# A change to a kernel

A Trainium2 kernel in raw Bass. Each change is traced through the code before it is run; then its result is given, and at the end why.

## The inputs

From the reference program:

~~~python
D_MODEL = 1024
BATCH = 1
SEQ = 256
DEPTH = 2
HEAD_DIM = 64
SB_HEADS = 8
FOX_HEADS = 8
DSA_HEADS = 8
DSA_KV_HEADS = 2
DSA_GROUP = DSA_HEADS // DSA_KV_HEADS
IDX_HEADS = 4
IDX_DIM = 64
BRANCH_WIDTH = SB_HEADS * HEAD_DIM
N_BRANCH = 3
D_FF = 4 * D_MODEL
ROPE_THETA = 500000.0
ROT_DIM = HEAD_DIM // 4
Q_BLOCK = 128
TOPK_MAX = 256
NORM_EPS = 1e-6
COL_SIZES = (
    SB_HEADS * HEAD_DIM, SB_HEADS * HEAD_DIM, SB_HEADS * HEAD_DIM,
    FOX_HEADS * HEAD_DIM, FOX_HEADS * HEAD_DIM, FOX_HEADS * HEAD_DIM,
    FOX_HEADS,
    DSA_HEADS * HEAD_DIM, DSA_KV_HEADS * HEAD_DIM, DSA_KV_HEADS * HEAD_DIM,
    IDX_HEADS * IDX_DIM, IDX_DIM, IDX_HEADS,
    N_BRANCH * D_MODEL,
)
COL_TOTAL = sum(COL_SIZES)
COL_SPLITS = tuple(sum(COL_SIZES[:i + 1]) for i in range(len(COL_SIZES) - 1))
N_MIXERS = 2
N_EVEN = (DEPTH + 1) // 2
N_ODD = DEPTH // 2
ALPHA = (2.0 * DEPTH) ** 0.25
BETA_INIT = (8.0 * DEPTH) ** -0.25
LN_EPS = 1e-5
GDN_K_HEADS = 4
GDN_V_HEADS = 8
def setup_inputs(seed=0):
    out = dict(first_inputs(seed))
    for name, value in second_inputs(seed + 1).items():
        if name != "x":
            out[name + "_2"] = value
    return out
def setup_inputs(seed=0):
    import zlib
    import numpy as np
    out = dict(_drawn_inputs(seed))
    spreads = {}
    factors = {'a_norm_w_2': 8.0, 'b_b_in_2': 4.734, 'b_sinks_2': 8.0, 'rel_bias_2': 2.714}
    for name, (base, spread) in spreads.items():
        noise = np.random.default_rng([zlib.crc32(name.encode()), seed]).standard_normal(out[name].shape)
        drawn = base * np.exp(spread * noise) if base else spread * noise
        out[name] = jnp.asarray(drawn.astype(out[name].dtype))
    for name, factor in factors.items():
        out[name] = (out[name] * factor).astype(out[name].dtype)
    return out
~~~

## The kernel

This version passes the check below. Parts that the changes do not touch are left out, as marked.

~~~python
from contextlib import ExitStack, contextmanager
import numpy as np
import concourse.bass as bass
from concourse import mybir
F32 = mybir.dt.float32
F32R = mybir.dt.float32r
I32 = mybir.dt.int32
U32 = mybir.dt.uint32
ALU = mybir.AluOpType
ACT = mybir.ActivationFunctionType
AX_X = mybir.AxisListType.X
P = 128
T = 256
NT = T // P
D = 1024
KC = D // P
DEPTH = 2
HD = 64
BW = 512
BANK = 512
SLOT = KC * BW
SLOTS = 6
# ... lines 23 to 29 stand in the diff
TAKEN = -3.4e38
DSA_TOPK = T // 4
ROPE_THETA, ROT = 500000.0, 16
ROPE_COLS = 8 + 640, 776, 1096
# ... lines 34 to 40 left out
SWA_HEADS, SWA_WINDOW = 16, 128
BUCKETS, MAX_DIST = 32, 128
# ... lines 43 to 49 left out
def constants():
# ... lines 51 to 67 left out
    bucket = np.where(dist < exact, dist, np.minimum(large, BUCKETS - 1))
# ... lines 69 to 73 left out
    at, cols = {}, 0
    for name, a in parts.items():
        at[name] = (cols, a.shape[1])
# ... lines 77 to 79 left out
class Core:
    def __init__(self, nc, ctx):
# ... lines 82 to 84 left out
        self.xT = self.sbuf("xT", [P, KC, T])
        self.banks = [ctx.enter_context(nc.psum_tensor(f"bank{i}", [P, BANK], F32)) for i in range(8)]
        self.scope, self.sems = ctx, []
    def sbuf(self, name, shape, dt=F32):
        return self.ctx.enter_context(self.nc.sbuf_tensor(name, shape, dt))[:]
    @contextmanager
    def weight_ring(self, name, slots):
        with self.nc.sbuf_tensor(f"{name}_ring", [P, slots, SLOT], F32) as ring:
# ... lines 93 to 95 left out
    def scratch(self, name, size=ARENA):
        with self.nc.sbuf_tensor(f"{name}_arena", [P, size], F32) as arena:
            self.arena = arena[:]
            yield
    def sem(self, name):
        s = self.scope.enter_context(self.nc.semaphore(name))
        self.sems.append(s)
        return s
    @contextmanager
    def semaphores(self):
        outer, self.sems = (self.scope, self.sems), []
        with ExitStack() as self.scope:
            yield self.sems
        self.scope, self.sems = outer
    def const(self, name):
        a, n = CONST_AT[name]
        return self.consts[:, a:a + n]
# ... lines 113 to 124 left out
class Weights:
    def __init__(self, core, tag, slots, plan):
        self.core, self.slots, self.plan = core, slots, plan
        self.landed = [core.sem(f"{tag}_landed{i}") for i in range(slots)]
        self.tile_used = core.sem(f"{tag}_tile_used")
    def tile(self, n, chunks, cols):
        return self.core.ring[:, n % self.slots, 0:chunks * cols].rearrange("p (c n) -> p c n", c=chunks)
    def load(self, sp, n):
        chunks, parts = self.plan[n]
        cols = sum(a.shape[2] for a in parts)
        at = 0
# ... lines 136 to 148 left out
    def wait(self, pe, n):
        before = sum(len(self.plan[i][1]) for i in range(n % self.slots, n + 1, self.slots))
        pe.wait_ge(self.landed[n % self.slots], 16 * before)
# ... lines 152 to 158 left out
        def _(sp):
            for s in sems:
                sp.sem_clear(s)
def row_broadcast(a):
    return a.rearrange("(o n) -> o n", o=1).broadcast_to([P, a.shape[0]])
class Affine:
    NAMES = ("final", "ln00", "ln01", "ln10", "ln11")
    def __init__(self, core, a):
        self.core = core
# ... lines 168 to 179 left out
    def fetch(self, sp, name):
        for i, source in enumerate(self.sources[name]):
            if source is not None:
                sp.dma_start(self.rows[:, i, :], row_broadcast(source)).then_inc(self.fetched, 16)
                self.count += 16
def norm_stage(core, tag, eps, gain, shift=None, natural=False, before=None, vectors=None):
    nc = core.nc
    y, at = core.part(0, NT, D)
    stats, at = core.part(at, NT, 12)
    mv, at = core.part(at, NT, 2)
    rstd, at = core.part(at, NT, 1)
# ... lines 191 to 204 left out
        def _(sp):
            if before is not None:
                before(sp)
# ... lines 208 to 268 left out
        def _(pool):
            if natural:
                natural_tile(pool, 0)
# ... lines 272 to 282 left out
def projection_stage(core, tag, w, jobs, before=None):
# ... lines 284 to 286 left out
    first, last = jobs[0][0], jobs[-1][0] + 1
    with nc.Block() as block:
        @block.sync
        def _(sp):
            if before is not None:
                before(sp)
            w.refill(sp, first, last)
        @block.tensor
        def _(pe):
            for n, (tile, form, cols, store) in enumerate(jobs):
# ... lines 297 to 316 left out
                mm.then_inc(w.tile_used, 1)
        @block.scalar
        def _(act):
            for n, (tile, form, cols, store) in enumerate(jobs):
                act.wait_ge(w.tile_used, tile + 1)
                store(act, 0, pair(core, n)[0]).then_inc(act_stored, 1)
        @block.vector
        def _(dve):
            for n, (tile, form, cols, store) in enumerate(jobs):
                dve.wait_ge(w.tile_used, tile + 1)
                store(dve, 1, pair(core, n)[1]).then_inc(dve_stored, 1)
# ... lines 328 to 333 left out
def keep_T(core, dst, factor=None):
# ... lines 335 to 339 left out
def keep_N(core, dst):
    def store(eng, half, bank):
        out = dst[:, half, :]
        return copy(eng, core, out, bank[:, 0:out.shape[1]])
    return store
def turn_stage(core, tag, src, dst, chunks, column=None):
    nc = core.nc
    turned = core.sem(f"{tag}_turned")
    act_stored = core.sem(f"{tag}_act_stored")
    dve_stored = core.sem(f"{tag}_dve_stored")
    column = column or (lambda t, c: src[:, t, c * P:(c + 1) * P])
    steps = [(n, range(2 * n, min(2 * n + 2, chunks))) for n in range(-(-chunks // 2))]
    with nc.Block() as block:
        @block.tensor
        def _(pe):
            for n, cs in steps:
# ... lines 356 to 362 left out
                mm.then_inc(turned, 1)
        def store(eng, n, cs):
            eng.wait_ge(turned, n + 1)
# ... lines 366 to 368 left out
        def _(act):
            for n, cs in steps[0::2]:
                store(act, n, cs).then_inc(act_stored, 1)
        @block.vector
        def _(dve):
            for n, cs in steps[1::2]:
                store(dve, n, cs).then_inc(dve_stored, 1)
class GateLogits:
    STEPS = 10
    def __init__(self, core, tag, w, first, out):
        self.core, self.w, self.first, self.out = core, w, first, out
        self.stored = core.sem(f"{tag}_logits_stored")
# ... lines 381 to 383 left out
    def step(self, pe, i):
        n = len(self.products)
        for half, t, c in self.products[n * i // self.STEPS:n * (i + 1) // self.STEPS]:
            if (t, c) == (0, 0):
                self.w.wait(pe, self.first + half)
            if half and c == 0:
                pe.wait_ge(self.stored, t + 1)
            mm = pe.matmul(self.core.banks[6 + t][:], self.core.xT[:, c, t * P:(t + 1) * P],
                           self.w.tile(self.first + half, KC, BW)[:, c, :], start=(c == 0), stop=(c == KC - 1))
            if (t, c) == (NT - 1, KC - 1):
                mm.then_inc(self.w.tile_used, 1)
    def store(self, dve, half):
        dve.wait_ge(self.w.tile_used, self.first + half + 1)
        for t in range(NT):
# ... lines 398 to 405 stand in the diff
    total, at = core.part(at, heads, NT)
    extra, at = core.part(at, heads, NT)
    s = {n: core.sem(f"{tag}_{n}") for n in ("scores", "masked", "sunk", "negated", "probs", "turned", "copied",
# ... lines 409 to 413 left out
    edges = (0, P), (P, TRI)
    with nc.Block() as block:
        @block.sync
        def _(sp):
            if logits is not None:
# ... lines 419 to 425 stand in the diff
                        pe.wait_ge(s["masked"], h - 1)
                    bank = core.banks[h % 2]
                    for t, (a, b) in enumerate(edges):
                        mm = pe.matmul(bank[:, a:b], q(h)[:, t * P:(t + 1) * P], k(h)[:, 0:b - a],
                                       start=True, stop=(bias is None))
# ... lines 431 to 448 stand in the diff
                    w = pT[:, h % 2, :]
                    pe.matmul(obank[0][g][:, c:c + HD], w[:, 0:P], v(h, 0), start=True, stop=True)
                    pe.matmul(obank[1][g][:, c:c + HD], w[:, P:2 * P], v(h, 0), start=True, stop=False)
                    pe.matmul(obank[1][g][:, c:c + HD], w[:, 2 * P:TRI], v(h, 1), start=False,
                              stop=True).then_inc(s["summed"], 1)
        @block.vector
# ... lines 455 to 470 stand in the diff
                    if sink is not None:
                        dve.tensor_scalar(top[:, h, :], top[:, h, :], sink[:, h:h + 1], None,
# ... lines 473 to 479 stand in the diff
                        dve.wait_ge(s["summed"], h - 1)
                    dve.tensor_copy(pT[:, h % 2, :], core.banks[2 + h % 2][:, 0:TRI]).then_inc(s["copied"], 1)
            if logits is not None:
                logits.store(dve, 1)
            if sink is not None:
                dve.wait_ge(s["sink_exp"], heads)
                dve.tensor_tensor(total, total, extra, ALU.add).then_inc(s["added"], 1)
                dve.wait_ge(s["added"], 1)
            dve.wait_ge(s["probs"], heads)
            dve.reciprocal(total, total).then_inc(s["inverse"], 1)
            dve.wait_ge(s["inverse"], 1)
            dve.wait_ge(s["summed"], heads)
            for t in range(NT):
                for g in range(heads // per_bank):
                    hs = slice(g * per_bank, (g + 1) * per_bank)
                    dve.tensor_tensor(out[:, t, g * BANK:(g + 1) * BANK].rearrange("p (h d) -> p h d", d=HD),
                                      obank[t][g][:].rearrange("p (h d) -> p h d", d=HD),
                                      total[:, hs, t:t + 1].broadcast_to([P, per_bank, HD]), ALU.mult)
        @block.scalar
# ... lines 499 to 512 stand in the diff
    nc = core.nc
    z, at = core.part(at, 2, TRI)
    small, at = core.part(at, 2, TRI)
    sp_, at = core.part(at, 2, TRI)
    w, at = core.part(at, 2, TRI)
    s = {n: core.sem(f"{tag}_{n}") for n in ("scores", "kept", "minus_abs", "exp", "log", "soft", "soft_masked",
# ... lines 519 to 524 left out
    with nc.Block() as block:
        @block.sync
        def _(sp):
            logits.refill(sp)
# ... lines 529 to 592 left out
        def _(act):
            for i in range(H + 1):
                h = i
                if h < H:
# ... lines 597 to 599 left out
                    act.copy(z[:, h % 2, :], core.banks[h % 2][:, 0:TRI]).then_inc(s["kept"], 1)
                    act.wait_ge(s["minus_abs"], h + 1)
                    act.activation(small[:, h % 2, :], small[:, h % 2, :], ACT.Exp).then_inc(s["exp"], 1)
                    act.wait_ge(s["exp"], h + 1)
                    act.activation(small[:, h % 2, :], small[:, h % 2, :], ACT.Ln, bias=1.0).then_inc(s["log"], 1)
# ... lines 605 to 645 left out
        def _(act):
            act.wait_ge(s["step"], 2)
            act.activation(e, e, ACT.Exp).then_inc(s["exp"], 1)
            act.wait_ge(s["exp"], 1)
            act.activation(e, e, ACT.Ln, bias=1.0).then_inc(s["log"], 1)
        @block.tensor
        def _(pe):
            pe.wait_ge(s["soft"], 1)
            bank = core.banks[0]
            pe.matmul(bank[0:8, 0:P], u2[:, 0, :], core.const("le"), start=True, stop=True)
            pe.matmul(bank[0:8, P:T], u2[:, 0, :], core.const("ones"), start=True, stop=False)
            pe.matmul(bank[0:8, P:T], u2[:, 1, :], core.const("le"), start=False, stop=True).then_inc(s["sums"], 1)
def angles_stage(core, positions, cos, sin, tmp):
    nc = core.nc
    s = {n: core.sem(f"angle_{n}") for n in ("loaded", "step", "done")}
# ... lines 661 to 667 left out
        def _(sp):
            sp.dma_start(pos, positions.rearrange("o (t p) -> p (o t)", p=P), allow_slow_non_contiguous=True)\
              .then_inc(s["loaded"], 16)
# ... lines 671 to 691 left out
        def _(act):
            act.wait_ge(s["done"], 1)
            act.activation(sin, sin, ACT.Sin)
            act.activation(cos, cos, ACT.Sin)
# ... lines 696 to 698 left out
    half = ROT // 2
# ... lines 700 to 722 left out
        def _(act):
            act.wait_ge(s["rotated"], 2 * NT)
            for t in range(NT):
                act.mul(flat[:, t, 0:512], proj[:, t, 8:520], HD ** -0.5)
                act.copy(flat[:, t, 768:1024], proj[:, t, 776:1032])
# ... lines 728 to 736 left out
def indexer_stage(core, tag, at, cT, wi, mask):
    nc = core.nc
    relu, at = core.part(at, 2, TRI)
    score, at = core.part(at, TRI)
    best, at = core.part(at, NT, 8)
    w, at = core.part(at, NT, 4)
    s = {n: core.sem(f"{tag}_{n}") for n in ("scaled", "dots", "relu", "added", "causal", "best", "taken", "chosen")}
    HI = 4
    edges = (0, P), (P, TRI)
    with nc.Block() as block:
        @block.tensor
        def _(pe):
            for h in range(HI):
                r = slice(HD * (h % 2), HD * (h % 2) + HD)
                for t, (a, b) in enumerate(edges):
                    mm = pe.matmul(core.banks[h][:, a:b], cT[r, 6 + h // 2, t * P:(t + 1) * P], cT[r, 8, 0:b - a],
                                   start=True, stop=True)
                mm.then_inc(s["dots"], 1)
        @block.scalar
        def _(act):
            for h in range(HI):
                act.wait_ge(s["dots"], h + 1)
                if h >= 2:
                    act.wait_ge(s["added"], NT * (h - 1))
                act.activation(relu[:, h % 2, :], core.banks[h][:, 0:TRI], ACT.Relu, scale=HD ** -0.5)\
                   .then_inc(s["relu"], 1)
# ... lines 763 to 802 left out
    prod, at = core.part(at, 4, BANK)
# ... lines 804 to 807 left out
        def _(sp):
            w.refill(sp, first, first + NB)
# ... lines 810 to 826 left out
        def _(act):
            for b in range(NB):
                for n in range(4):
                    act.activation(logits[b][:, n, :], logits[b][:, n, :], ACT.Sigmoid).then_inc(s["sigmoid"], 1)
# ... lines 831 to 851 left out
def output_stage(core, tag, w, first, yT, alpha=None):
# ... lines 853 to 856 left out
        def _(sp):
            w.refill(sp, first, first + 2)
# ... lines 859 to 869 left out
        def _(dve):
            for half in range(2):
                dve.wait_ge(w.tile_used, first + half + 1)
                for t in range(NT):
                    xs = core.x[:, t, half * BANK:(half + 1) * BANK]
                    add_to_x(dve, xs, core.banks[2 * half + t][:], alpha)
# ... lines 876 to 879 left out
def mlp_stage(core, tag, w, first, steps, gated, alpha=None, before=None):
# ... lines 881 to 894 left out
    with ExitStack() as memory:
        def sbuf(name, shape, dt):
            return memory.enter_context(nc.sbuf_tensor(f"{tag}_{name}", shape, dt))[:]
# ... lines 898 to 901 left out
        def raw(u):
# ... lines 903 to 1038 left out
def layer(core, a, w, i):
    vectors = core.sem("layer_vectors")
    def first_loads(sp):
        for k, name in enumerate(("g_mix", "g_mlp")):
            sp.dma_start(core.affine.layer[:, k, :], a[name][i].rearrange("(p k) -> p k", k=KC)).then_inc(vectors, 16)
        sp.dma_start(core.b_forget, row_broadcast(a["b_forget"][i])).then_inc(vectors, 16)
        w.fill(sp)
    with core.scratch("mixer", MIXER_ARENA), core.nc.sbuf_tensor("cproj", [P, NT, C_COLS], F32) as cproj:
        core.cproj = cproj[:]
        norm_stage(core, "mix_norm", RMS_EPS, core.affine.layer[:, 0, :], before=first_loads,
                   vectors=(vectors, 48))
        brT = [None] * 3
        at = 0
        for b in range(3):
            brT[b], at = core.part(at, BW // P, T)
        br, at = core.part(at, NT, BW)
        qT, at = core.part(at, 4, T)
        kT, at = core.part(at, 4, T)
        v, at = core.part(at, NT, BW)
        logits = [core.part(MIXER_ARENA - (2 - b) * 4 * BANK, 4, BANK)[0] for b in range(2)]
# ... lines 1059 to 1072 left out
        softmax_stage(core, "forget", at2, 8, head_rows(qT), head_rows(kT),
                      lambda h, j: v[:, j, h * HD:(h + 1) * HD], lambda h, t: core.const("neg")[:, P * t:P + 2 * P * t], br,
                      bias=(lambda h: core.const("ident")[0:8, h:h + 1].broadcast_to([8, P]), cum[0:8, :]),
                      logits=GateLogits(core, "forget", w, 11, logits[1]))
        turn_stage(core, "b_turn", br, brT[1], BW // P)
        at = 3 * (BW // P) * T + NT * BW
        flat, end = core.part(at, NT, 9 * P)
        tmp, end = core.part(end, 320)
        rope_stage(core, "rope", core.cproj, flat, core.cos, core.sin, tmp)
        cT, end = core.part(end, 9, T)
        turn_stage(core, "c_fold", flat, cT, 9)
# ... lines 1084 to 1090 stand in the diff
        turn_stage(core, "c_turn", br, brT[2], BW // P)
        y, at = core.part(at + TRI + 4 * BANK, NT, D)
        gate_stage(core, "gate", at, w, 15, brT, logits, y)
        turn_stage(core, "y_turn", y, core.xT, KC, lambda t, c: y[:, t, c::KC])
# ... lines 1095 to 1097 left out
    tidy(core, core.sems)
# ... lines 1099 to 1113 left out
def start_stage(core, a):
    loaded = core.sem("start_loaded")
    with core.nc.Block() as block:
        @block.sync
        def _(sp):
            sp.dma_start(core.consts[:], a["consts"]).then_inc(loaded, 16)
# ... lines 1120 to 1125 stand in the diff
    with core.nc.Block() as block:
        @block.sync
        def _(sp):
            sp.dma_start(out.rearrange("o (t p) d -> p (o t) d", p=P), core.x[:]).then_inc(stored, 16)
            sp.wait_ge(stored, 16)
def build(nc, a, out, until=9, part=None):
    ctx = ExitStack()
    with ctx:
        core = Core(nc, ctx)
        core.cos = core.sbuf("cos", [P, NT, ROT // 2])
        core.sin = core.sbuf("sin", [P, NT, ROT // 2])
        core.b_forget = core.sbuf("b_forget", [P, 8])
# ... lines 1138 to 1144 stand in the diff
        with core.weight_ring("dense", SLOTS):
            if until != 2:
                with core.semaphores():
                    first = Weights(core, "layer", SLOTS, None)
# ... lines 1149 to 1155 left out
        if until > 1 and part is None:
            with core.weight_ring("moe", MOE_SLOTS), core.scratch("moe", MOE_ARENA):
                moe_stages(core, a)
                norm_stage(core, "ln11", LN_EPS, core.affine.gain[:, 4, :], core.affine.shift[:, 4, :], natural=True)
        end_stage(core, out)
def gdn_stages(core, a, w, more):
    nc = core.nc
    free = {"slot0": core.ring[:, 0, :], "slots3-5": core.ring[:, 3:SLOTS, :].rearrange("p a b -> p (a b)"),
            "more": more}
    at = {name: 0 for name in free}
    def extra(*shape, where="slots3-5"):
        n = int(np.prod(shape))
        assert at[where] + n <= free[where].shape[1]
        v = free[where][:, at[where]:at[where] + n]
        at[where] += n
        if len(shape) == 2:
            v = v.rearrange("p (a b) -> p a b", a=shape[0])
        if len(shape) == 3:
            v = v.rearrange("p (a b c) -> p a b c", a=shape[0], b=shape[1])
        return v
    raw, end = core.part(0, 16, PAD + T)
    z, end = core.part(end, NT, D)
    ba, end = core.part(end, NT, 16)
    conv = extra(16, T, where="slot0")
# ... lines 1180 to 1190 stand in the diff
    kv, raw_end = core.part(0, NT, 12, P)
    order = [(b // 12, b % 12) for b in range(24)]
    turn_stage(core, "kv_turn", None, kv.rearrange("p t c d -> p (t c d)").rearrange("p (a b) -> p a b", b=T), 12,
# ... lines 1194 to 1200 left out
    kdec, end2 = core.part(end2, 8, P)
    qd, end2 = core.part(end2, 8, P)
    o, end2 = core.part(end2, NT, D)
    assert raw_end <= 16 * (PAD + T)
    beta = ba[:, :, 0:8]
    gdn_decay_stage(core, a, ba, beta, g, kv, kbg, kdec)
    AT, S, TT, qkT, kb = extra(16, P), extra(16, P), extra(16, P), extra(16, P), extra(16, P)
    W, B, DT = extra(4, 4, P), extra(4, 4, P, where="more"), extra(4, 4, P, where="more")
    gdn_scores_stage(core, conv, beta, g, kb, qd, DT, AT, qkT)
    gdn_inverse_stage(core, AT, S, TT, W, B)
    vn, vn1 = kb, W.rearrange("p a b c -> p (a b) c")
    gdn_scan_stage(core, S, qkT, kv, kbg, kdec, qd, kb[:, 0:8, :], kb[:, 8:16, :], TT[:, 0:8, :], TT[:, 8:16, :], o)
    gdn_out_stage(core, a, o, z, sqo=AT.rearrange("p a b -> p (a b)"), st=core.part(end2, 16)[0],
# ... lines 1214 to 1220 stand in the diff
        @block.sync
        def _(sp):
            sp.dma_start(wload[0:CONV * 16, :], a["a_conv_w_2"][0].rearrange("j (c p) -> (j c) p", p=P))\
              .then_inc(s["loaded"], 16)
        @block.tensor
        def _(pe):
# ... lines 1227 to 1232 stand in the diff
            dve.wait_ge(s["padded"], 1)
            dve.wait_ge(s["turned"], 1)
            dve.tensor_copy(wconv, core.banks[0][:, 0:CONV * 16]).then_inc(s["taps"], 1)
            dve.wait_ge(s["taps"], 1)
            n = 0
            for group in range(4):
                for j in range(CONV):
                    for c in range(4 * group, 4 * group + 4):
# ... lines 1241 to 1243 left out
                        else:
                            dve.wait_ge(s["tap"], n - 3)
                            op = dve.scalar_tensor_tensor(out=conv[:, c, :], in0=raw[:, c, j:j + T], scalar=tap,
                                                          in1=conv[:, c, :], op0=ALU.mult, op1=ALU.add)
                        op.then_inc(s["tap"], 1)
                        n += 1
# ... lines 1250 to 1258 stand in the diff
    nc = core.nc
    s = {n: core.sem(f"qknorm_{n}") for n in ("squares", "sums", "shifted", "root", "inverse")}
    with nc.Block() as block:
        @block.gpsimd
        def _(pool):
            for c in range(8):
                pool.tensor_tensor(sq[:, c, :], conv[:, c, :], conv[:, c, :], ALU.mult).then_inc(s["squares"], 1)
        @block.tensor
        def _(pe):
            for n in range(4):
                pe.wait_ge(s["squares"], 2 * (n + 1))
                pe.matmul(core.banks[n][:], core.const("ones"), sq[:, 2 * n:2 * n + 2, :].rearrange("p a b -> p (a b)"),
                          start=True, stop=True).then_inc(s["sums"], 1)
# ... lines 1272 to 1286 left out
        def _(act):
            for n in range(4):
                act.wait_ge(s["shifted"], n + 1)
                v = rn[:, 2 * n:2 * n + 2, :]
                act.activation(v, v, ACT.Sqrt).then_inc(s["root"], 1)
def gdn_decay_stage(core, a, ba, beta, g, kv, kbg, kdec):
    nc = core.nc
    s = {n: core.sem(f"gdecay_{n}") for n in ("loaded", "exp", "step", "log", "g", "sums", "exps")}
    u = ba[:, :, 8:16]
    with nc.Block() as block:
        @block.sync
        def _(sp):
            sp.dma_start(g["alog"], row_broadcast(a["a_a_log_2"][0])).then_inc(s["loaded"], 16)
            sp.dma_start(g["dt"], row_broadcast(a["a_dt_bias_2"][0])).then_inc(s["loaded"], 16)
        @block.scalar
        def _(act):
            act.wait_ge(s["loaded"], 32)
            act.activation(g["alog"], g["alog"], ACT.Exp).then_inc(s["exp"], 1)
            act.wait_ge(s["step"], 2)
            act.activation(g["minus"], g["minus"], ACT.Exp).then_inc(s["exp"], 1)
            act.wait_ge(s["exp"], 2)
            act.activation(g["minus"], g["minus"], ACT.Ln, bias=1.0).then_inc(s["log"], 1)
            act.wait_ge(s["exps"], 1)
            act.activation(g["eg"], g["gc"], ACT.Exp).then_inc(s["exp"], 1)
            act.activation(g["dec"], g["dec"], ACT.Exp).then_inc(s["exp"], 1)
        @block.vector
        def _(dve):
# ... lines 1314 to 1318 left out
            dve.wait_ge(s["loaded"], 32)
            then(dve.tensor_tensor(u, u, g["dt"].rearrange("p (o h) -> p o h", o=1).broadcast_to([P, NT, 8]), ALU.add))
            then(dve.scalar_tensor_tensor(out=g["minus"], in0=u, scalar=-1.0, in1=u, op0=ALU.mult, op1=ALU.min))
# ... lines 1322 to 1342 left out
        def _(pe):
            pe.wait_ge(s["g"], 1)
            gs = g["g"].rearrange("p t h -> p (t h)")
            pe.matmul(core.banks[0][:, 0:16], core.const("le"), gs, start=True, stop=True)
            pe.matmul(core.banks[0][:, 16:24], core.const("ones"), gs[:, 0:8], start=True, stop=True)\
              .then_inc(s["sums"], 1)
def gdn_scores_stage(core, conv, beta, g, kb, qd, DT, AT, qkT):
    nc = core.nc
    s = {n: core.sem(f"gscore_{n}") for n in ("rows", "diff", "decay", "kb", "qd_exp", "dots", "AT", "qk")}
# ... lines 1352 to 1441 left out
        def _(pool):
            for k in range(LEVELS):
                for n in range(4):
                    if k >= 1:
                        pool.wait_ge(s["S0"], n + 1) if k == 1 else pool.wait_ge(s["W_dots"], 4 * (k - 2) + n + 1)
                    pool.tensor_tensor(B[:, n, :, :], AT[:, grp[n], :], each(k), ALU.mult).then_inc(s["masked"], 1)
# ... lines 1448 to 1495 left out
                dve.tensor_tensor(S[:, grp[n], :], core.const("ident").rearrange("p (o m) -> p o m", o=1)
                                  .broadcast_to([P, 4, P]), B[:, n, :, :], ALU.subtract).then_inc(s["S0"], 1)
# ... lines 1498 to 1510 left out
def gdn_scan_stage(core, S, qkT, kv, kbg, kdec, qd, vn0, vn1, state, wT, o):
# ... lines 1512 to 1515 left out
    with nc.Block() as block:
        @block.tensor
        def _(pe):
            def per_head(bank, g, products, sem):
# ... lines 1520 to 1524 left out
                mm.then_inc(s[sem], 1)
# ... lines 1526 to 1558 left out
        def _(act):
            for g in range(2):
                act.wait_ge(s["w"], g + 1)
                act.mul(flat(wT[:, 4 * g:4 * g + 4, :]), core.banks[2 + g][:], -1.0).then_inc(s["wT"], 1)
# ... lines 1563 to 1565 left out
def gdn_out_stage(core, a, o, z, sqo, st, nw):
    nc = core.nc
    s = {n: core.sem(f"gout_{n}") for n in ("loaded", "square", "sum", "mean", "root", "inverse", "step", "gated")}
# ... lines 1569 to 1571 left out
    with nc.Block() as block:
        @block.sync
        def _(sp):
            sp.dma_start(nw, row_broadcast(a["a_norm_w_2"][0])).then_inc(s["loaded"], 16)
        @block.gpsimd
        def _(pool):
            pool.wait_ge(s["loaded"], 16)
            for t in range(NT):
                pool.wait_ge(s["square"], t + 1)
                v = z[:, t, :].rearrange("p (h d) -> p h d", d=P)
                pool.tensor_tensor(v, v, nwb, ALU.mult).then_inc(s["gated"], 1)
        @block.scalar
        def _(act):
            for t in range(NT):
                act.activation(sqo[:, t * D:(t + 1) * D], o[:, t, :], ACT.Square).then_inc(s["square"], 1)
            act.wait_ge(s["mean"], 1)
            act.activation(st, st, ACT.Sqrt).then_inc(s["root"], 1)
# ... lines 1589 to 1604 left out
                dve.wait_ge(s["gated"], t + 1)
                dve.tensor_tensor(o[:, t, :], o[:, t, :], z[:, t, :], ALU.mult)
class Band:
# ... lines 1608 to 1648 stand in the diff
          .then_inc(self.sems["back"], 16)
def swa_stages(core, a, w, first):
    qT, at = core.part(0, 8, T)
    kT, at = core.part(at, 2, T)
    v, at = core.part(at, NT, P)
    bias, at = core.part(at, SWA_HEADS, T)
    out, at = core.part(at, NT, D)
    bq, bk, bv, sink = core.band.bq, core.band.bk, core.band.bv, core.band.sink
    def fetch(sp):
        core.band.fetch(sp, bias)
        core.affine.fetch(sp, "ln10")
# ... lines 1660 to 1679 left out
    softmax_stage(core, "swa", at, SWA_HEADS, lambda h: qT[HD * (h % 2):HD * (h % 2) + HD, h // 2, :],
# ... lines 1681 to 1683 left out
                  ready=(core.band.sems["back"], 16))
    turn_stage(core, "swa_turn", out, core.xT, KC, lambda t, c: out[:, t, c::KC])
    output_stage(core, "swa_out", w, first + 3, core.xT, ALPHA)
def router_stage(core, a, r, acc, fill):
    nc = core.nc
    s = {n: core.sem(f"route_{n}") for n in ("loaded", "logits", "step", "exp", "chosen", "ranks")}
    lg, top, oh, sel = r["logits"], r["top"], r["onehot"], r["sel"]
    with nc.Block() as block:
        @block.sync
        def _(sp):
            sp.dma_start(r["w"], rows(a["moe_router_2"][0], KC)).then_inc(s["loaded"], 16)
            fill(sp)
        @block.tensor
        def _(pe):
            pe.wait_ge(s["loaded"], 16)
# ... lines 1699 to 1702 left out
            mm.then_inc(s["logits"], 1)
# ... lines 1704 to 1712 left out
        def _(act):
            for t in range(NT):
                act.mul(acc[:, t, :], core.x[:, t, :], ALPHA)
            act.wait_ge(s["exp"], 1)
            act.activation(r["e"], r["e"], ACT.Exp).then_inc(s["exp"], 1)
        @block.vector
        def _(dve):
# ... lines 1720 to 1724 left out
            dve.wait_ge(s["logits"], 1)
# ... lines 1726 to 1740 left out
                    then(dve.tensor_scalar(r["part"][:, t, i, :], oh[:, t, i, :], weight[:, t:t + 1], None, ALU.mult))
# ... lines 1742 to 1754 left out
                then(dve.tensor_scalar(r["more"], r["busiest"], float(n * CAP), None, ALU.is_gt))
# ... lines 1756 to 1776 left out
        mm = pe.transpose(core.banks[6][0:CAP, t * P:(t + 1) * P], r["weigh"][:, t, :], core.const("ident"))
# ... lines 1778 to 1786 left out
    for half in range(2):
        mm = pe.matmul(banks[half][:], r["weightT_before"][:, t, :], r["ye"][:, half * BANK:(half + 1) * BANK],
                       start=True, stop=True)
# ... lines 1790 to 1799 left out
def expert_stage(core, w, e, following, r, acc):
# ... lines 1801 to 1804 left out
    s = r["sems"]
# ... lines 1806 to 1814 left out
    def raw(u):
        n, kind, i, part = units[u]
# ... lines 1817 to 1826 left out
        def _(sp):
            for n in range(n_tiles):
                sp.wait_ge(s["weight_low"], tile_end[n] + 1)
                if n + w.slots < len(w.plan):
                    w.load(sp, n + w.slots)
# ... lines 1832 to 1946 left out
        def _(sp):
            for x in s.values():
                sp.sem_clear(x)
            for slot in range(w.slots):
                used = sum(len(w.plan[n][1]) for n in range(slot, n_tiles, w.slots))
                sp.sem_inc(w.landed[slot], -16 * used)
def round_start_stage(core, r):
    s = r["sems"]
    with core.nc.Block() as block:
        @block.tensor
        def _(pe):
            turn_weights(pe, core, r, s)
            pe.wait_ge(s["weightT"], 1)
            gather(pe, core, r, s)
        @block.vector
        def _(dve):
            choose(dve, r, 0, s)
            round_off_x(dve, core, r, s)
        @block.scalar
        def _(act):
            act.wait_ge(s["weigh_turned"], 1)
            act.copy(r["weightT"].rearrange("p a b -> p (a b)"), core.banks[6][:, 0:NT * P]).then_inc(s["weightT"], 1)
            act.wait_ge(s["gathered"], 1)
            round_x(act, core, r, s)
        @block.gpsimd
        def _(pool):
            pool.memset(r["weightT_before"], 0.0)
            pool.memset(r["ye"], 0.0)
    tidy(core, s.values())
def round_end_stage(core, r, acc):
    s = r["sems"]
    with core.nc.Block() as block:
        @block.tensor
        def _(pe):
            for t in range(NT):
                spread(pe, core, r, t, core.banks[2 * t:2 * t + 2]).then_inc(s["spread"], 1)
        @block.vector
        def _(dve):
            for t in range(NT):
                dve.wait_ge(s["spread"], t + 1)
                for half in range(2):
                    v = acc[:, t, half * BANK:(half + 1) * BANK]
                    dve.tensor_tensor(v, v, core.banks[2 * t + half][:], ALU.add)
        @block.gpsimd
        def _(pool):
            pool.tensor_scalar(r["rank"], r["rank"], float(-CAP), None, ALU.add)
    tidy(core, s.values())
def moe_stages(core, a):
    nc = core.nc
    at = 0
    r = {"slot": core.const("slot")}
    acc, at = core.part(at, NT, D)
    for name, shape in (("w", (KC, E)), ("logits", (NT, E)), ("top", (NT, 8)), ("index", (NT, 8)), ("indexf", (NT, 8)),
                        ("onehot", (NT, 2, E)), ("part", (NT, 2, E)), ("sel", (NT, E)), ("gates", (NT, E)),
                        ("rank", (NT, E)), ("e", (NT,)), ("p", (NT,)), ("busiest", (1,)), ("count", (1,)),
                        ("more", (1,)), ("rounds", (1,)),
                        ("pick", (NT, CAP)), ("weigh", (NT, CAP)), ("weightT", (NT, P)), ("weightT_before", (NT, P)),
                        ("ye", (D,)), ("sg", (2, FB))):
# ... lines 2005 to 2011 left out
    s = r["sems"] = {n: core.sem(f"moe_{n}") for n in (
# ... lines 2013 to 2017 left out
        for name, shape in (("high", [P, UNITS, SLOT // 2]), ("low", [P, UNITS, SLOT // 2]), ("xh", [P, KC, CAP]),
                            ("xl", [P, KC, CAP]), ("hh", [P, 2, 2, CAP]), ("hl", [P, 2, 2, CAP])):
# ... lines 2020 to 2030 left out
        def _(sp):
            for n in range(w.slots):
                sp.wait_ge(w.landed[n], 16 * len(w.plan[n][1]))
        @block.vector
        def _(dve):
            dve.tensor_copy(core.x[:, 0, :], acc[:, 0, :])
        @block.scalar
        def _(act):
            act.copy(core.x[:, 1, :], acc[:, 1, :])
def second_block(core, a, part=None, until=9):
    with core.semaphores():
        gdn = Weights(core, "gdn", SLOTS, None)
# ... lines 2043 to 2048 stand in the diff
        d = a["ffn_w_down_2"][0]
        mid.plan = mlp_plan(FFN_DIM // FB, lambda n: (KC, [g[:, :, n * FB:(n + 1) * FB], u[:, :, n * FB:(n + 1) * FB]]),
                            lambda n: (2, [rows_by_chunk(d[n * FB:(n + 1) * FB, :])]))
        swa_first = len(mid.plan)
        b_in, b_out = rows(a["b_w_in_2"][0], KC), rows(a["b_w_out_2"][0], KC)
        q_dim = SWA_HEADS * HD
# ... lines 2055 to 2064 left out
                def _(sp):
                    gdn.fill(sp)
        with core.scratch("gdn", 14848), core.nc.sbuf_tensor("gdn_more", [P, SLOT], F32) as more:
# ... lines 2068 to 2071 left out
        mlp_stage(core, "ffn", mid, 0, FFN_DIM // FB, gated=True, alpha=ALPHA,
                  before=lambda sp: core.affine.fetch(sp, "ln01"))
# ... lines 2074 to 2081 left out
        tidy(core, core.sems)
# ... lines 2083 to 2096 left out
~~~

## The check

Each version is built for the chip and then run in the instruction-level simulator with its race detector on. The run must end, and the outputs must be finite and agree with the reference within bounds. A version can fail by a data race, a semaphore race, a deadlock, NaN or inf, wrong values, a read of memory that it has not written, or a refusal by the build. The simulator fills memory that was never written with NaN and refuses most reads of bytes that still belong to an earlier tile.

## Change 1, to the kernel above

~~~diff
--- before.py
+++ after.py
@@ -23,7 +23,7 @@
 MOE_SLOTS = 4
 ARENA = 15232
 MOE_ARENA = 6400
-MIXER_ARENA = 15616
+MIXER_ARENA = 16256
 TRI = 3 * P
 NEG = -1.0e30
 MASKED = -3.0e38
@@ -398,8 +398,8 @@
             dve.tensor_copy(self.out[:, 2 * half + t, :], self.core.banks[6 + t][:]).then_inc(self.stored, 1)
 def softmax_stage(core, tag, at, heads, q, k, v, mask, out, bias=None, sink=None, ready=None, logits=None):
     nc = core.nc
-    z, at = core.part(at, 2, TRI)
-    p, at = core.part(at, 2, TRI)
+    z, at = core.part(at, 3, TRI)
+    p, at = core.part(at, 3, TRI)
     pT, at = core.part(at, 2, TRI)
     top, at = core.part(at, heads, NT)
     minus, at = core.part(at, heads, NT)
@@ -419,7 +419,7 @@
                 logits.refill(sp)
         @block.tensor
         def _(pe):
-            for i in range(heads + 2):
+            for i in range(heads + 3):
                 h = i
                 if h < heads:
                     if h >= 2:
@@ -431,18 +431,18 @@
                         if bias is not None:
                             mm = pe.matmul(bank[:, a:b], bias_lhs(h), bias_rhs[:, 0:b - a], start=False, stop=True)
                     mm.then_inc(s["scores"], 1)
-                if logits is not None:
+                if logits is not None and i < logits.STEPS:
                     logits.step(pe, i)
-                h = i - 1
+                h = i - 2
                 if 0 <= h < heads:
                     pe.wait_ge(s["probs"], h + 1)
                     if h >= 2:
                         pe.wait_ge(s["copied"], h - 1)
                     for j in range(3):
                         mm = pe.transpose(core.banks[2 + h % 2][:, j * P:(j + 1) * P],
-                                          p[:, h % 2, j * P:(j + 1) * P], core.const("ident"))
+                                          p[:, h % 3, j * P:(j + 1) * P], core.const("ident"))
                     mm.then_inc(s["turned"], 1)
-                h = i - 2
+                h = i - 3
                 if h >= 0:
                     pe.wait_ge(s["copied"], h + 1)
                     g, c = h // per_bank, (h % per_bank) * HD
@@ -455,16 +455,16 @@
         def _(dve):
             if ready is not None:
                 dve.wait_ge(*ready)
-            for i in range(heads + 2):
+            for i in range(heads + 3):
                 h = i
                 if logits is not None and i == logits.STEPS // 2:
                     logits.store(dve, 0)
                 if h < heads:
                     dve.wait_ge(s["scores"], h + 1)
-                    if h >= 2:
-                        dve.wait_ge(s["probs"], h - 1)
+                    if h >= 3:
+                        dve.wait_ge(s["probs"], h - 2)
                     for t, (a, b) in enumerate(edges):
-                        op = dve.tensor_tensor_reduce(z[:, h % 2, a:b], core.banks[h % 2][:, a:b], mask(h, t),
+                        op = dve.tensor_tensor_reduce(z[:, h % 3, a:b], core.banks[h % 2][:, a:b], mask(h, t),
                                                       1.0, -3.0e38, ALU.add, ALU.max, top[:, h, t:t + 1])
                     op.then_inc(s["masked"], 1)
                     dve.wait_ge(s["masked"], h + 1)
@@ -473,7 +473,7 @@
                                           ALU.max).then_inc(s["sunk"], 1)
                         dve.wait_ge(s["sunk"], h + 1)
                     dve.tensor_scalar(minus[:, h, :], top[:, h, :], -1.0, None, ALU.mult).then_inc(s["negated"], 1)
-                h = i - 2
+                h = i - 3
                 if h >= 0:
                     dve.wait_ge(s["turned"], h + 1)
                     if h >= 2:
@@ -499,14 +499,14 @@
         def _(act):
             for h in range(heads):
                 act.wait_ge(s["negated"], h + 1)
-                if h >= 2:
-                    act.wait_ge(s["turned"], h - 1)
+                if h >= 3:
+                    act.wait_ge(s["turned"], h - 2)
                 if sink is not None:
                     for t in range(NT):
                         op = act.activation(extra[:, h, t:t + 1], sink[:, h:h + 1], ACT.Exp, bias=minus[:, h, t:t + 1])
                     op.then_inc(s["sink_exp"], 1)
                 for t, (a, b) in enumerate(edges):
-                    op = act.activation(p[:, h % 2, a:b], z[:, h % 2, a:b], ACT.Exp, bias=minus[:, h, t:t + 1],
+                    op = act.activation(p[:, h % 3, a:b], z[:, h % 3, a:b], ACT.Exp, bias=minus[:, h, t:t + 1],
                                         accum_out=total[:, h, t:t + 1])
                 op.then_inc(s["probs"], 1)
 def stick_stage(core, tag, at, qT, kT, v, out, logits):
@@ -1084,7 +1084,7 @@
         mask, free = core.part(at, TRI)
         indexer_stage(core, "index", free, cT, core.cproj[:, :, 1096:1100], mask)
         logits.append(core.part(at + TRI, 4, BANK)[0])
-        assert at + TRI + 4 * BANK <= at + NT * 9 * P + 320 and end + 6 * TRI + 8 * 8 <= MIXER_ARENA - 8 * BANK
+        assert at + TRI + 4 * BANK <= at + NT * 9 * P + 320 and end + 8 * TRI + 8 * 8 <= MIXER_ARENA - 8 * BANK
         softmax_stage(core, "sparse", end, 8, head_rows(cT), head_rows(cT, lambda h: 4 + h // 4),
                       lambda h, j: core.cproj[:, j, 648 + HD * (h // 4):648 + HD * (h // 4) + HD],
                       lambda h, t: mask[:, P * t:P + 2 * P * t], br, logits=GateLogits(core, "sparse", w, 13, logits[2]))
@@ -1120,6 +1120,7 @@
             sp.dma_start(core.x[:], a["x"].rearrange("o (t p) d -> p (o t) d", p=P)).then_inc(loaded, 16)
             core.affine.load_columns(sp, a, loaded)
             core.affine.fetch(sp, "final")
+            core.band.load(sp)
             sp.wait_ge(loaded, 16 * 5)
 def end_stage(core, out):
     stored = core.sem("end_stored")
@@ -1138,7 +1139,6 @@
         core.affine = Affine(core, a)
         core.band = Band(core, a)
         start_stage(core, a)
-        core.band.prepare()
         with core.scratch("start"):
             tmp, _ = core.part(0, 36)
             angles_stage(core, a["positions"], core.cos, core.sin, tmp)
@@ -1180,11 +1180,11 @@
     def keep_raw(c0):
         return keep_T(core, raw[:, c0:c0 + 4, PAD:PAD + T])
     projection_stage(core, "gdn_proj", w, [(c, "T", BW, keep_raw(4 * c)) for c in range(4)]
-                     + [(4 + h, "N", BW, keep_N(core, z[:, :, h * BW:(h + 1) * BW])) for h in range(2)]
-                     + [(6, "N", 16, keep_N(core, ba))], before=lambda sp: core.affine.fetch(sp, "ln00"))
+                     + [(4, "N", 16, keep_N(core, ba))], before=lambda sp: core.affine.fetch(sp, "ln00"))
     wconv, end2 = core.part(end, CONV * 16)
     wload, end2 = core.part(end2, P)
-    conv_stage(core, a, raw, conv, wload, wconv, z, ba)
+    conv_stage(core, a, w, 5, raw, conv, wload, wconv, z, ba)
+    core.band.prepare_stage()
     sq, end2 = core.part(end, 8, T)
     rn, end2 = core.part(end2, 8, T)
     qk_norm_stage(core, conv, sq, rn)
@@ -1214,7 +1214,7 @@
                   nw=core.part(end2 + 16, P)[0])
     turn_stage(core, "gdn_turn", o, core.xT, KC, lambda t, c: o[:, t, c::KC])
     output_stage(core, "gdn_out", w, 7, core.xT, ALPHA)
-def conv_stage(core, a, raw, conv, wload, wconv, z, ba):
+def conv_stage(core, a, w, first, raw, conv, wload, wconv, z, ba):
     nc = core.nc
     s = {n: core.sem(f"conv_{n}") for n in ("loaded", "turned", "taps", "padded", "tap", "silu")}
     with nc.Block() as block:
@@ -1227,6 +1227,13 @@
             pe.wait_ge(s["loaded"], 16)
             pe.transpose(core.banks[0][:, 0:CONV * 16], wload[0:CONV * 16, :], core.const("ident")[0:64, 0:64])\
               .then_inc(s["turned"], 1)
+            for half in range(2):
+                w.wait(pe, first + half)
+                for t in range(NT):
+                    for c in range(KC):
+                        mm = pe.matmul(core.banks[1 + 2 * half + t][:], core.xT[:, c, t * P:(t + 1) * P],
+                                       w.tile(first + half, KC, BW)[:, c, :], start=(c == 0), stop=(c == KC - 1))
+                mm.then_inc(w.tile_used, 1)
         @block.vector
         def _(dve):
             dve.memset(raw[:, :, 0:PAD], 0.0).then_inc(s["padded"], 1)
@@ -1250,9 +1257,13 @@
         @block.scalar
         def _(act):
             act.activation(ba[:, :, 0:8], ba[:, :, 0:8], ACT.Sigmoid)
-            for t in range(NT):
-                act.activation(z[:, t, :], z[:, t, :], ACT.Silu)
             for group in range(4):
+                if group >= 2:
+                    half = group - 2
+                    act.wait_ge(w.tile_used, first + half + 1)
+                    for t in range(NT):
+                        act.activation(z[:, t, half * BANK:(half + 1) * BANK], core.banks[1 + 2 * half + t][:],
+                                       ACT.Silu)
                 act.wait_ge(s["tap"], 16 * (group + 1))
                 act.activation(conv[:, 4 * group:4 * group + 4, :], conv[:, 4 * group:4 * group + 4, :], ACT.Silu)
 def qk_norm_stage(core, conv, sq, rn):
@@ -1608,41 +1619,46 @@
     def __init__(self, core, a):
         self.core, self.a = core, a
         self.rows = core.sbuf("band_rows", [SWA_HEADS, TRI])
+        self.rel = core.sbuf("rel_bias", [BUCKETS, SWA_HEADS])
         small = core.sbuf("swa_vectors", [P, 160])
         self.bq, self.bk, self.bv, self.sink = small[:, 0:8], small[:, 8:10], small[:, 16:144], small[:, 144:160]
         self.copies = core.nc.dram_tensor("band_copies", [P, SWA_HEADS, TRI], F32).ap()
-        self.sems = {n: core.sem(f"band_{n}") for n in ("loaded", "row", "windowed", "stored", "vectors", "back")}
-    def prepare(self):
-        core, a, s = self.core, self.a, self.sems
-        b = a["b_b_in_2"][0]
+        self.sems = {n: core.sem(f"band_{n}") for n in ("loaded", "row", "windowed", "stored", "back")}
+    def load(self, sp):
+        b = self.a["b_b_in_2"][0]
         q_dim = SWA_HEADS * HD
-        with core.nc.sbuf_tensor("rel_bias", [BUCKETS, SWA_HEADS], F32) as rel, core.nc.Block() as block:
+        loaded = self.sems["loaded"]
+        sp.dma_start(self.rel, self.a["rel_bias_2"]).then_inc(loaded, 16)
+        sp.dma_start(self.sink, row_broadcast(self.a["b_sinks_2"][0])).then_inc(loaded, 16)
+        sp.dma_start(self.bq, b[0:q_dim].rearrange("(c p) -> p c", p=P), allow_slow_non_contiguous=True)\
+          .then_inc(loaded, 16)
+        for r in range(2):
+            sp.dma_start(self.bk[HD * r:HD * r + HD, :], b[q_dim:q_dim + P].rearrange("(c p) -> p c", p=HD),
+                         allow_slow_non_contiguous=True).then_inc(loaded, 16)
+        sp.dma_start(self.bv, row_broadcast(b[q_dim + P:q_dim + 2 * P])).then_inc(loaded, 16)
+    def prepare_stage(self):
+        core, s = self.core, self.sems
+        with core.nc.Block() as block:
             @block.sync
             def _(sp):
-                sp.dma_start(rel[:], a["rel_bias_2"]).then_inc(s["loaded"], 16)
-                sp.dma_start(self.sink, row_broadcast(a["b_sinks_2"][0])).then_inc(s["vectors"], 16)
-                sp.dma_start(self.bq, b[0:q_dim].rearrange("(c p) -> p c", p=P), allow_slow_non_contiguous=True)\
-                  .then_inc(s["vectors"], 16)
-                for r in range(2):
-                    sp.dma_start(self.bk[HD * r:HD * r + HD, :], b[q_dim:q_dim + P].rearrange("(c p) -> p c", p=HD),
-                                 allow_slow_non_contiguous=True).then_inc(s["vectors"], 16)
-                sp.dma_start(self.bv, row_broadcast(b[q_dim + P:q_dim + 2 * P])).then_inc(s["vectors"], 16)
                 sp.wait_ge(s["windowed"], 1)
                 sp.dma_start(self.copies.rearrange("i h v -> h i v"),
                              self.rows.rearrange("h (o v) -> h o v", o=1).broadcast_to([SWA_HEADS, P, TRI]))\
                   .then_inc(s["stored"], 16)
             @block.tensor
             def _(pe):
-                pe.wait_ge(s["loaded"], 16)
-                pe.matmul(core.banks[0][0:SWA_HEADS, 0:TRI], rel[:], core.const("bucket")[0:BUCKETS, :],
+                pe.wait_ge(s["loaded"], 16 * 6)
+                pe.matmul(core.banks[0][0:SWA_HEADS, 0:TRI], self.rel, core.const("bucket")[0:BUCKETS, :],
                           start=True, stop=True).then_inc(s["row"], 1)
             @block.vector
             def _(dve):
                 dve.wait_ge(s["row"], 1)
                 dve.tensor_tensor(self.rows, core.banks[0][0:SWA_HEADS, 0:TRI],
                                   core.const("window")[0:SWA_HEADS, :], ALU.add).then_inc(s["windowed"], 1)
-                dve.wait_ge(s["vectors"], 16 * 5)
-                dve.tensor_scalar(self.bq, self.bq, HD ** -0.5, None, ALU.mult)
+            @block.scalar
+            def _(act):
+                act.wait_ge(s["loaded"], 16 * 6)
+                act.mul(self.bq, self.bq, HD ** -0.5)
     def fetch(self, sp, bias):
         sp.wait_ge(self.sems["stored"], 16)
         sp.dma_start(bias, bass.AP(self.copies.tensor, P - 1, [[SWA_HEADS * TRI - 1, P], [TRI, SWA_HEADS], [1, T]]))\
@@ -2043,6 +2059,7 @@
         w_in = rows(a["a_w_in_2"][0], KC)
         w_out = rows(a["a_w_out_2"][0], KC)
         edges = [(c, min(c + BW, 3088)) for c in range(0, 3088, BW)]
+        edges = edges[0:4] + edges[6:] + edges[4:6]
         gdn.plan = [(KC, [w_in[:, :, s:e]]) for s, e in edges] + [(KC, [w_out[:, :, h * BW:(h + 1) * BW]]) for h in range(2)]
         mid = Weights(core, "mid", SLOTS, None)
         g, u = rows(a["ffn_w_gate_2"][0], KC), rows(a["ffn_w_up_2"][0], KC)
~~~

### Trace

1. The hunks in order.
 - `MIXER_ARENA` goes from 15616 to 16256 columns.
 - `softmax_stage`: `z` and `p` get three slots, indexed `h % 3`. The transpose moves to `i - 2`, and the value product and copy to `i - 3`. Loops run to `heads + 3`, and the gate steps are guarded by `i < logits.STEPS`.
 - The sparse assert now uses `8 * TRI`.
 - `start_stage` calls `core.band.load(sp)`, and `build` drops `core.band.prepare()`.
 - `gdn_stages`: `ba` is tile 4, and z tiles 5 and 6 leave the projection. `conv_stage` gets `w, 5`, and `prepare_stage` follows it.
 - `conv_stage`: PE adds z products into banks 1 to 4, and ACT applies Silu from those banks into `z`.
 - `Band`: `rel` becomes persistent, one semaphore `loaded` replaces two, and the `bq` scaling moves to ACT.
 - `second_block`: `edges` is reordered.

2. Mixer space. For the sparse call, `at = 3*4*256 + 2*512 = 4096`. Then `flat` ends at 6400, `tmp` at 6720 and `cT` at 9024. The assert needs 9024 + 3072 + 64 = 12160 against 16256 − 4096 = 12160. It holds with nothing to spare, and the four `heads × NT` parts take exactly 64.
 For SBUF, the mixer scope is 65024 bytes plus `cproj` at 8 bytes per column. With the columns of `ROPE_COLS` and the slice `1096:1100` that is near 8800, so about 73.8 KB. The gdn scope holds 14848*4 + 4096*4 = 75776 bytes over the same ring, so the mixer is not the larger of these two. The only other growth is `rel`, at 64 bytes per partition.

3. Softmax slots. Can ACT overwrite `p[:, 0, :]` at h = 3 before head 0 is transposed? It waits `turned >= 1`, which is head 0's transpose. Can DVE overwrite `z` slot 0 at h = 3? It waits `probs >= 1`, the activation of head 0 that reads it. At h = 7 the waits are turned 5 and probs 5, both naming head 4, whose slot is 4 % 3 = 1 = 7 % 3. Both reuses are ordered.

4. Softmax progress, 8 heads.
 - PE trip 0 issues scores 0, and trip 1 issues scores 1.
 - Trip 2 waits masked 1, issues scores 2, then waits probs 1 and transposes head 0.
 - Trip 3 waits masked 2 and probs 2, transposes head 1, then waits copied 1. DVE's trip 3 supplies that: it needs scores 4 and probs 1, then turned 1, all already issued.
 - Middle, i = 5: DVE stores logits half 0 at its start, after its trip 4, which needed turned 2 from PE trip 3. PE `step(5)` waits for that store and gets it.
 - Last, i = 10: only the value product of head 7 runs, waiting copied 8. The logits guard skips i = 10, and steps 0 to 9 cover all products.
 No cycle appears. The `pT` slot wait `summed >= h - 1` and the bank wait `copied >= h - 1` still name head h − 2.

5. Band loads. Six transfers signal `loaded`: rel, sink, bq, two of bk, and bv. Both waits ask for 16 * 6 = 96, the full total, so partial increments of several DMAs cannot meet them early. The Trainium skill's page on DMA says only the full count proves landing, and this wait takes it. The matmul has K = 32 and M = 16, from SBUF into bank 0. `start_stage` still waits only its own 16 * 5, on a different semaphore. `fetch` waits `stored`, whose producer in `prepare_stage` is issued earlier. ACT scaling SBUF `bq` is legal.

6. Tile order. The edges of 3088 columns are six of 512 and one of 16, seven in all. The new order is columns 0 to 2047 as tiles 0 to 3, columns 3072 to 3087 as tile 4, columns 2048 to 2559 as tile 5 and columns 2560 to 3071 as tile 6. The w_out halves remain tiles 7 and 8. The job `(4, "N", 16, ...)` and `first = 5` agree with that. `tile_used` is 5 after the projection, and the ACT waits of 6 and 7 match the two increments in `conv_stage`.

7. Where do tiles 5 and 6 live? `tile` uses `core.ring[:, n % self.slots, ...]` with `SLOTS = 6`. Tile 5 is in slot 5. Tile 6 is in slot 0, with 8*512 = 4096 columns, the whole slot.
 What else uses slot 0? `"slot0": core.ring[:, 0, :]` and `conv = extra(16, T, where="slot0")`, also 16*256 = 4096 columns. So `conv` covers exactly the bytes of tile 6.
 Formerly slot 0 held the 16-column ba tile, consumed inside `projection_stage`, whose block ended before any `conv` write. Now tile 6 is read inside `conv_stage`.

8. Is there an order inside `conv_stage` between the PE reads of tile 6 and the DVE writes of `conv`? PE runs the transpose with `.then_inc(s["turned"], 1)`, then 16 matmuls on tile 5, then `w.wait(pe, 6)` and 16 matmuls reading slot 0. DVE waits `padded`, `turned` and `taps`, then starts its taps at group 0 writing `conv[:, 0, :]`, later gated only by `tap`. The increment of `turned` precedes every z matmul, and no DVE wait names `tile_used` or the z products. Lines 1241 to 1243 are left out, but they sit inside the tap loop between the shown branches; the visible later taps carry only the `tap` wait.
 With real numbers: chunk c overwrites slot-0 columns 256c to 256c + 255, and tile 6 chunk c' is columns 512c' to 512c' + 511. DVE writes to chunks 0 and 1 hit the weight chunk c' = 0 that PE reads first for half 1.

9. Could the fetch of tile 6 also collide? The refill after tile 0 is used targets slot 0, and its landing is now first waited for by PE in `conv_stage`. DVE does not wait on `landed`. The refill body is left out, but tile 6 can only go to slot 0. ACT also rewrites `conv` after each group, and its group 0 and 1 Silu come before its first wait on `tile_used`.

10. Remaining places. Banks 1 to 4 are apart from bank 0, which DVE reads. ACT reads banks 1 and 2 after `tile_used` 6 while PE writes 3 and 4, so no bank is shared. Slot 5 is taken only by later `extra` calls after the block, as far as printed lines show.

11. Weighing. The softmax deepening, the band move and the space all close. The `conv`/tile 6 overlap in ring slot 0 is a true overlap with no semaphore between DVE (and ACT in its groups 0 to 2) writing and PE reading it. It holds on every schedule, since no edge exists. Wrong or mixed weights would follow, but the race detector should meet the unordered access first. The forecast is a data race in `conv_stage`.

Verdict before the run: it fails with a data race (chance of passing: 3 in 100).

### Result

The version failed with a data race.

~~~text
RaceCondition: Single-core race (core 0)
READ(dense_ring) without proper synchronization with prior op WRITE(dense_ring) which is DVE instruction #712, but this READ is only synchronized with DVE instructions through #697.
Prior Instruction I-4481 : DVE TensorScalarPtr wait:S[conv_tap]>=9 out=[dt.float32@dense_ring_set:[[24576, 128], [1, 256]]] in=[dt.float32@gdn_arena_set+3:[[14848, 128], [1, 256]], dt.float32@gdn_arena_set+6272:[[14848, 128], [1, 1]], dt.float32@dense_ring_set:[[24576, 128], [1, 256]]] op0=AluOpType.mult reverse0=False op1=AluOpType.add reverse1=False apply_transpose=False is_tensor_scalar_addr=False is_scalar_tensor_tensor=True is_tensor_tensor_scan=False negate_second_output=False  update:S[conv_tap]++1
Current Instruction I-4437 :  PE Matmult wait:S[gdn_landed0]>=32 out=[dt.float32@bank3_set:[[512, 128], [1, 512]]] in=[dt.float32@dense_ring_set:[[24576, 128], [1, 512]], dt.float32@xT_set:[[2048, 128], [1, 128]]] start_tensor_calc=True stop_tensor_calc=False tile_size=(128, 128) tile_position=(0, 0) 
~~~

## Trying a fix

Steps 7 and 8 found it: PE I-4437 reads tile 6 (gdn_landed0 >= 32, slot 0) into bank3, unordered after DVE I-4481 writes conv there (conv_tap >= 9). Swapping conv with B and DT, 4096 columns each way, separates them.

~~~diff
--- before.py
+++ after.py
@@ -1177,5 +1177,5 @@
     z, end = core.part(end, NT, D)
     ba, end = core.part(end, NT, 16)
-    conv = extra(16, T, where="slot0")
+    conv = extra(16, T, where="more")
     def keep_raw(c0):
         return keep_T(core, raw[:, c0:c0 + 4, PAD:PAD + T])
@@ -1206,5 +1206,5 @@
     gdn_decay_stage(core, a, ba, beta, g, kv, kbg, kdec)
     AT, S, TT, qkT, kb = extra(16, P), extra(16, P), extra(16, P), extra(16, P), extra(16, P)
-    W, B, DT = extra(4, 4, P), extra(4, 4, P, where="more"), extra(4, 4, P, where="more")
+    W, B, DT = extra(4, 4, P), extra(4, 4, P, where="slot0"), extra(4, 4, P, where="slot0")
     gdn_scores_stage(core, conv, beta, g, kb, qd, DT, AT, qkT)
     gdn_inverse_stage(core, AT, S, TT, W, B)
~~~

With conv in gdn_more, neither DVE nor ACT touches slot 0 while tile 6 lands and is read. B and DT enter slot 0 only in later blocks, and the plan of nine tiles sends nothing there after tile 6. Both areas are filled exactly. The main risk is a left-out line that loads a mid tile into slot 0 while B is alive, or a later fault the first one hid; both look unlikely. Chance of passing: 88 in 100.

The patched version passed the check.

The pass confirms the swap: `conv` no longer shares bytes with tile 6, so the fault is cured with no added wait. The pass is a simulator run; the patch was not run on a chip. The z products still run beside the taps, and no part of the change is given up. In exchange, `B` and `DT` hold slot 0 in later stages. That no `mid` tile lands there meanwhile was a guess at left-out lines; the pass bears it out. The printed code shows no second place to mend.

## Why change 1 failed

Rule: a buffer may share a weight tile's ring slot only if its accesses are ordered after the tile's landing and last reader, or before the tile's load into the slot. The message and the code give it. Before the change, slot 0 held the 16-column `ba` tile, consumed in `projection_stage`, whose block ended before `conv` was written.

The Trainium skill's architecture page adds that engines run in parallel unless a semaphore joins them, so a chip could multiply by overwritten weights (not run).

The trace in hindsight. The forecast of the trace was right, and steps 7 and 8 decided it.

Step 9's question of the tile 6 load against the `conv` writes rests on the left-out refill body, and the message names no such pair. In the patched version the question does not arise, since `conv` left slot 0. Step 2's `cproj` size was an estimate, and step 8 leaned on unseen lines of the tap loop; the message shows that a later tap carries only the `conv_tap` wait. The patched version's pass settles, in the simulator, the doubts over softmax slots, the band loads and mixer space.

To carry over. When a weight tile's use moves into a later stage, compute its ring slot and compare it with every buffer that stage overlays on the ring, then look for an order, by a wait or by the end of a block (for a load already issued, the end of a block counts behind a wait on its landing), between the tile's load and reads on one side and the overlay's accesses on the other.
